# A change to a kernel

A Trainium2 kernel in raw Bass. Each change is traced through the code before it is run; then its result is given, and at the end why.

## The inputs

From the reference program:

~~~python
D_MODEL = 1024
BATCH = 1
SEQ = 512
DEPTH = 2
DEC_BATCH = 1
DEC_SEQ = 64
PAST_LEN = 128
CHUNK = 64
N_META = 16
N_AB = (DEPTH + 1) // 2
N_POOL = DEPTH // 2
A_HEADS = 4
A_DK = 128
A_DV = 128
A_KW = A_HEADS * A_DK
A_VW = A_HEADS * A_DV
B_HEADS = 4
B_DH = 128
B_QW = B_HEADS * B_DH
IDX_HEADS = 4
IDX_DIM = 64
TOPK_MAX = 256
Q_BLOCK = 128
MIX_W = A_VW + B_QW
IN_SPLITS = (A_KW, A_KW, A_VW, A_VW, B_QW, B_DH, B_DH, IDX_HEADS * IDX_DIM, IDX_DIM, IDX_HEADS)
IN_COLS = sum(IN_SPLITS)
ROPE_THETA = 500000.0
ROT_FRAC = 4
POOL_WINDOWS = (2, 4, 8, 16)
POOL_GROUP = D_MODEL // len(POOL_WINDOWS)
POOL_HIST = max(POOL_WINDOWS) - 1
D_FF = 2816
RMS_EPS = 1e-6
NEG_BIG = -1e30
kernel_name = 'hybrid_streaming_hgrn2_dsa_pool_step'
_drawn_inputs = setup_inputs
def setup_inputs(seed: int = 0) -> dict:
    key = jax.random.key(seed)
    ks = jax.random.split(key, 25)
    f32 = jnp.float32
    def nrm(k, shape, scale=1.0):
        return jax.random.normal(k, shape, f32) * scale
    def gain(k, shape):
        return 1.0 + 0.05 * jax.random.normal(k, shape, f32)
    return {
        'x_prompt': nrm(ks[0], (BATCH, SEQ, D_MODEL)),
        'x_sample': nrm(ks[1], (DEC_BATCH, DEC_SEQ, D_MODEL)),
        'cache_k': nrm(ks[2], (N_AB, DEC_BATCH, PAST_LEN, B_DH)),
        'cache_v': nrm(ks[3], (N_AB, DEC_BATCH, PAST_LEN, B_DH)),
        'cache_ki': nrm(ks[4], (N_AB, DEC_BATCH, PAST_LEN, IDX_DIM)),
        'state_hgrn': nrm(ks[5], (N_AB, DEC_BATCH, A_HEADS, A_DK, A_DV), 0.5),
        'state_pool': nrm(ks[6], (N_POOL, DEC_BATCH, POOL_HIST, D_MODEL)),
        'meta_tokens': nrm(ks[7], (N_META, D_MODEL)),
        'norm_ffn1': gain(ks[8], (DEPTH, D_MODEL)),
        'ffn1_wg': nrm(ks[9], (DEPTH, D_MODEL, D_FF), D_MODEL ** -0.5),
        'ffn1_wu': nrm(ks[10], (DEPTH, D_MODEL, D_FF), D_MODEL ** -0.5),
        'ffn1_wd': nrm(ks[11], (DEPTH, D_FF, D_MODEL), D_FF ** -0.5),
        'norm_mix': gain(ks[12], (DEPTH, D_MODEL)),
        'norm_ffn2': gain(ks[13], (DEPTH, D_MODEL)),
        'ffn2_wg': nrm(ks[14], (DEPTH, D_MODEL, D_FF), D_MODEL ** -0.5),
        'ffn2_wu': nrm(ks[15], (DEPTH, D_MODEL, D_FF), D_MODEL ** -0.5),
        'ffn2_wd': nrm(ks[16], (DEPTH, D_FF, D_MODEL), D_FF ** -0.5),
        'ab_w_in': nrm(ks[17], (N_AB, D_MODEL, IN_COLS), D_MODEL ** -0.5),
        'ab_w_out': nrm(ks[18], (N_AB, MIX_W, D_MODEL), MIX_W ** -0.5),
        'hgrn_lb_logits': nrm(ks[19], (N_AB, A_KW), 0.5),
        'hgrn_out_norm': gain(ks[20], (N_AB, A_VW)),
        'attn_q_norm': gain(ks[21], (N_AB, B_DH)),
        'attn_k_norm': gain(ks[22], (N_AB, B_DH)),
        'pool_w': nrm(ks[23], (N_POOL, len(POOL_WINDOWS), POOL_GROUP, POOL_GROUP), POOL_GROUP ** -0.5),
        'pool_scale': gain(ks[24], (N_POOL, D_MODEL)),
    }
def setup_inputs(seed=0):
    import zlib
    import numpy as np
    out = dict(_drawn_inputs(seed))
    spreads = {}
    factors = {'state_hgrn': 6.342,
     'hgrn_out_norm': 3.187,
     'attn_q_norm': 8.0,
     'norm_ffn2': 3.29,
     'pool_scale': 4.641}
    for name, (base, spread) in spreads.items():
        noise = np.random.default_rng([zlib.crc32(name.encode()), seed]).standard_normal(out[name].shape)
        drawn = base * np.exp(spread * noise) if base else spread * noise
        out[name] = __import__('jax').numpy.asarray(drawn.astype(out[name].dtype))
    for name, factor in factors.items():
        out[name] = (out[name] * factor).astype(out[name].dtype)
    return out
~~~

## The kernel

This version passes the check below. Parts that the changes do not touch are left out, as marked.

~~~python
from contextlib import ExitStack
import numpy as np
import concourse.bass as bass
from concourse import mybir
F32 = mybir.dt.float32
F16 = mybir.dt.float16
BF16 = mybir.dt.bfloat16
U32 = mybir.dt.uint32
AXIS_X = mybir.AxisListType.X
ACT = mybir.ActivationFunctionType
ALU = mybir.AluOpType
P = 128
# ... lines 13 to 17 left out
NT = N_PROMPT + N_SAMPLE
HALF = NT // 2
SMP0, TAIL0 = MAIN, MAIN + N_SAMPLE
DC = D_MODEL // P
FC = D_FF // P
HEADS, DH = 4, 128
IDX_HEADS, IDX_DIM = 4, 64
# ... lines 25 to 33 left out
FFN_UNITS = FC + DC
# ... lines 35 to 37 left out
QW = DC // 2 * P
STEP_W, MIX_W = 4 * QW, 7 * QW
WSLOT = 8 * QW
# ... lines 41 to 51 stand in the diff
VW = DH + IDX_HEADS
TILES = 5
ROWS = [P, P, P, P, N_SAMPLE + TAIL]
# ... lines 55 to 61 left out
LOAD0 = {0: 0, 1: FFN_UNITS, 2: FFN_UNITS + IN_UNITS}
LOAD0[3] = LOAD0[2] + FFN_UNITS
LOAD0[5] = LOAD0[3] + FFN_UNITS
# ... lines 65 to 67 left out
def build(nc, d):
    with ExitStack() as ctx:
        def sb(name, shape, dt=F32):
            return ctx.enter_context(nc.sbuf_tensor(name, shape, dt))
        def sem(name):
            return ctx.enter_context(nc.semaphore(name))
        resid = sb("resid", [P, DC, NT])
        BIG = 42240
# ... lines 76 to 87 left out
        wmax, _, wexp, wdown, wscale, wback = (scales[:, 72 + 2 * i:74 + 2 * i] for i in range(6))
# ... lines 89 to 101 left out
        ones = sb("ones", [P, P])
# ... lines 103 to 106 left out
        ARENA = BIG - PREP0
        arena = big[:, PREP0:BIG]
        W16_0 = ARENA - 2 * MIX_W
        w16 = arena[:, W16_0:ARENA].bitcast(F16).rearrange("p (b a n) -> p b a n", b=2, a=2)
        HN = (FC + 2) * NT
        hid_half = arena[:, 0:HN].rearrange("p (s n) -> p s n", n=HALF)
        hid = arena[:, 0:HN].rearrange("p (s n) -> p s n", n=NT)
# ... lines 114 to 121 stand in the diff
            top[0] += n
            assert top[0] <= ARENA, top[0]
            return arena[:, top[0] - n:top[0]]
# ... lines 125 to 130 left out
        w_out = arena[:, 0:OUT_UNITS * DC * P].rearrange("p (u n) -> p u n", u=OUT_UNITS)
# ... lines 132 to 141 left out
        probs = [x.rearrange("p (h n) -> p h n", h=HEADS)
                 for x in (eg[:, 0:HEADS * 528], arena[:, past_w_out:past_w_out + HEADS * 528])]
# ... lines 144 to 181 left out
        assert top[0] <= W16_0
# ... lines 183 to 186 left out
        ps = ctx.enter_context(nc.psum_tensor("ps", [P, 8, 512], F32))
        psf = ps[:, :, :].rearrange("p b n -> p (b n)")
        rnorm_all = psf[:, 6 * 512:6 * 512 + NT]
        junk = [work.bitcast(F16)[:, 0:DN_W], xop.rearrange("p a q c n -> p (a q c n)")[:, 0:DN_W]]
        hall = [ps[:, 7, 304 + part:305 + part] for part in range(2)]
# ... lines 192 to 198 stand in the diff
                bank = 7 - 4 * b
            return ps[:, bank, 300 + b:301 + b]
        def top_half(ap):
# ... lines 202 to 210 left out
        wall_done = sem("wall_done")
        wexp_done, wdown_done = sem("wexp_done"), sem("wdown_done")
        wscale_done = sem("wscale_done")
        wback_done = sem("wback_done")
# ... lines 215 to 222 left out
        rows_done, mix_done, whigh1_done = sem("rows_done"), sem("mix_done"), sem("whigh1_done")
        wlow1_done = sem("wlow1_done")
        prod_done = [sem("prod_done%d" % b) for b in range(2)]
# ... lines 226 to 234 stand in the diff
        resid_done = sem("resid_done")
        square_done = sem("square_done")
        sumsq_zero = sem("sumsq_zero")
# ... lines 238 to 256 left out
        def _(sync):
# ... lines 258 to 268 left out
            def load_first(f):
                for b in range(2):
                    sync.wait_ge(wlow_done, f * FFN_UNITS + b + 1)
                    load(d["w_up"][f], b, b, STEP_W)
            def load_ffn(f, first=True):
                if first:
                    load_first(f)
                with sync.Fori(1, PAIRS) as i:
                    for b in range(2):
                        sync.wait_ge(wlow1_done, 2 * i + b - 1 + f * FC)
                        sync.wait_ge(mix_done, 2 * i + b - 1 + f * FC)
                        load(d["w_up"][f], 2 * i + b, b, STEP_W)
                with sync.Fori(0, DC // 2) as i:
                    for b in range(2):
                        sync.wait_ge(wlow_done, 2 * i + f * FFN_UNITS + FC + b + 1)
                        load(d["w_dn"][f], 2 * i + b, b, FC * P)
            load_ffn(0)
            for b in range(2):
                sync.wait_ge(wlow_done, FFN_UNITS + b + 1)
# ... lines 288 to 297 left out
            with sync.Fori(0, DC) as i:
                sync.wait_ge(resid_done, i + 2 + 5 * DC + 1)
                sync.dma_start(d["y"][:, bass.ds(i, 1), :], resid[:, bass.ds(i, 1), :]).then_inc(s["y_out"], 16)
            sync.wait_ge(s["y_out"], 16 * DC)
        @block.gpsimd
        def _(pool):
# ... lines 304 to 314 left out
            def mix_weights(stage, u, b):
                f = FFN_OF_STAGE[stage]
                if u < 2:
                    pool.wait_ge(rows_done, f * FFN_UNITS + u + 1)
                else:
                    pool.wait_ge(weights_in[b], 16 * ((u + LOAD0[stage]) // 2 + 1))
                    pool.wait_ge(wlow_done, f * FFN_UNITS + u + 1)
# ... lines 322 to 374 left out
            g.tensor_tensor(zf, gate_a, gate_b, ALU.add).then_inc(s["gate_logf"], 1)
# ... lines 376 to 417 left out
            for gi in POOL_SHARE:
                cs, step, k = slice(2 * gi, 2 * gi + 2), 1, 0
                src = ue[:, cs]
                while step < POOL_WINDOWS[gi]:
                    dst = (sums, sums2)[k % 2][:, cs]
                    lo = 2 * step - 1
# ... lines 424 to 434 left out
        def _(act):
# ... lines 436 to 459 left out
            def bound(stage, u, b, width=STEP_W, past_up=False):
                n = u + LOAD0[stage]
                f = FFN_OF_STAGE[stage]
                act.wait_ge(weights_in[b], 16 * ((n - b) // 2 + 1) if isinstance(n, int) else n * 8 + 16 - 8 * b)
                if isinstance(u, int) and u < 2:
                    out = wslot[:, b, STEP_W:WSLOT]
                else:
                    act.wait_ge(rows_done, u + f * FFN_UNITS)
                    out = junk[past_up][:, 0:width]
                a.activation(out, wslot[:, b, 0:width], ACT.Square, accum_out=wmax[:, b:b + 1]).then_inc(rows_done, 1)
            def step_high1(stage, u, b, slot_busy=True):
                f = FFN_OF_STAGE[stage]
                act.wait_ge(wscale_done, u + f * FFN_UNITS + 1)
                if not isinstance(u, int) or u >= 2:
                    act.wait_ge(prod_done[b], (u - b) // 2 * 7 + 7 * PAIRS * f if isinstance(u, int)
                                else (u - b) * 7 // 2 + 7 * PAIRS * f)
                elif slot_busy:
                    act.wait_ge(unit_done, DONE0[stage] - 2 + u + 2 + 1)
                a.activation(w16[:, b, 0, 0:3 * QW], wslot[:, b, QW:STEP_W], ACT.Copy, scale=wscale[:, b:b + 1]) \
                    .then_inc(whigh1_done, 1)
            def step_high2(stage, u, b):
                act.wait_ge(mix_done, u + FFN_OF_STAGE[stage] * FC + 1)
                a.activation(w16[:, b, 0, 3 * QW:MIX_W], wslot[:, b, STEP_W:WSLOT], ACT.Copy,
                             scale=wscale[:, b:b + 1]).then_inc(whigh_done, 1)
            def down_high(stage, u, b):
                f = FFN_OF_STAGE[stage]
                act.wait_ge(wscale_done, u + f * FFN_UNITS + 1)
                if isinstance(u, int) and u < FC + 2:
                    act.wait_ge(prod_done[b], 7 * PAIRS * (f + 1))
                else:
# ... lines 490 to 514 stand in the diff
                a.activation(hid16[:, c, 0], hid[:, c + 2], ACT.Copy, scale=hscale[:, part:part + 1]) \
                    .then_inc(hhigh_done, 1)
            X_FROM = [xf[:, 0:4, 0:HALF], xf[:, 4:8, 0:HALF], tf[:, 0], xf[:, 4:8, HALF:NT], tf[:, 1], tf[:, 2], tf[:, 3]]
            X_READY = [(x_scaled, 16, 0), (x_scaled, 16, 4), (x_mixed, 6, 0), (x_scaled, 16, 12), (x_mixed, 6, 2),
                       (x_mixed, 6, 4), (x_mixed4, 2, 0)]
            def x_highs(f, q):
                ready, each, first = X_READY[q]
                for k in range(2):
                    n = 2 * k + 2 if ready is x_scaled else k + 1
                    act.wait_ge(ready, each * f + first + n)
                    a.activation(xop[:, 0, q, 2 * k:2 * k + 2], X_FROM[q][:, 2 * k:2 * k + 2], ACT.Copy).then_inc(x_high, 1)
            def turn(stage, i, head=()):
# ... lines 527 to 549 stand in the diff
            def first_turn(stage):
                f = FFN_OF_STAGE[stage]
                x_highs(f, 0)
                if stage == 0:
                    step_high1(stage, 1, 1, False)
                x_highs(f, 1)
# ... lines 556 to 572 stand in the diff
                f = FFN_OF_STAGE[stage]
                first_turn(stage)
                with act.Fori(1, HEAD_PAIRS) as i:
                    turn(stage, i)
                turn(stage, HEAD_PAIRS)
                for i in range(HEAD_PAIRS + 1, PAIRS):
                    at = 3 * (i - HEAD_PAIRS - 1)
                    turn(stage, i, range(at, at + 3))
# ... lines 581 to 585 left out
                with act.Fori(0, DC // 2 - 2) as i:
# ... lines 587 to 591 left out
                down_high(stage, FFN_UNITS - 2, 0)
                bound(stage, FFN_UNITS - 1, 1, DN_W, True)
# ... lines 594 to 634 left out
            for n, dst in enumerate((kit, qit[:, 0], qit[:, 1])):
                act.wait_ge(unit_done, U + n + 1)
                a.activation(split(dst), halves(2 * (n % 2)), ACT.Copy).then_inc(s["raw_evac"], 1)
            for t in range(TILES):
                act.wait_ge(s["ai_mm"], t + 1)
                a.activation(va[0:ROWS[t], t], ps[0:ROWS[t], 4 + t % 2, :], ACT.Copy).then_inc(s["ai_evac"], 1)
            n = 0
            for t in range(TILES):
                for h in range(IDX_HEADS):
# ... lines 644 to 646 left out
                    bank = 4 + 2 * (n % 2)
                    a.activation(relu_sc[0:ROWS[t], n % 2, 0:WIDTH[t]],
                                 psf[0:ROWS[t], bank * 512:bank * 512 + WIDTH[t]], ACT.Relu,
                                 scale=IDX_DIM ** -0.5).then_inc(s["relu_done"], 1)
                    n += 1
            act.wait_ge(unit_done, U + 3 + 1)
            a.activation(split(kt), halves(2), ACT.Copy).then_inc(s["raw_evac"], 1)
# ... lines 654 to 661 left out
            for h in range(HEADS):
                act.wait_ge(unit_done, U + 8 + h + 1)
                a.activation(split(zf[:, h]), halves(2 * (h % 2)), ACT.Copy).then_inc(s["raw_evac"], 1)
# ... lines 665 to 668 left out
            a.activation(gate_a, gate_a, ACT.Ln, bias=ones[:, 0:1]).then_inc(s["gate_l1"], 1)
# ... lines 670 to 673 left out
            a.activation(rqs[:, 0:4], ps[:, 4, 0:16].rearrange("p (t h) -> p t h", t=4), ACT.Sqrt, bias=eps[:, 0:1],
                         scale=1.0 / DH)
            a.activation(rqs[0:ROWS[4], 4], ps[0:ROWS[4], 4, 16:20], ACT.Sqrt, bias=eps[0:ROWS[4], 0:1],
                         scale=1.0 / DH).then_inc(s["qroot_done"], 1)
# ... lines 678 to 714 left out
            for t in range(TILES):
# ... lines 716 to 718 left out
                a.activation(kd_tok[0:ROWS[t], t], ps[0:ROWS[t], 6 + t % 2, :], ACT.Copy).then_inc(s["kdt_evac"], 1)
# ... lines 720 to 735 left out
            a.activation(o_root[0:ROWS[4], 16:20], ps[0:ROWS[4], 0, 16:20], ACT.Sqrt, bias=eps[0:ROWS[4], 0:1],
                         scale=1.0 / DH).then_inc(s["oroot_done"], 1)
# ... lines 738 to 779 left out
        def _(dve):
# ... lines 781 to 813 left out
            def x_operands(stage):
# ... lines 815 to 823 left out
                def mix(t, k):
                    lo, hi = slice(2 * k, 2 * k + 2), slice(4 + 2 * k, 6 + 2 * k)
# ... lines 826 to 830 left out
                    v.tensor_tensor(tf[:, t, lo], left, right, ALU.subtract).then_inc(x_mixed, 1)
# ... lines 832 to 862 left out
            def add_one(base, c, b):
                dve.wait_ge(square_done, c + base + 1)
                dve.wait_ge(sumsq_done, c + base)
                v.tensor_tensor(square_sum[:, 0:NT], square_sum[:, 0:NT], square[:, b, :], ALU.add).then_inc(sumsq_done, 1)
            def add_squares(base, i, b):
                add_one(base, i + b, b)
            def update_chunk(stage, unit, c, b, factor):
                dve.wait_ge(unit_done, unit + 2 + 1)
                r = split(resid[:, bass.ds(c, 1), :].rearrange("p a n -> p (a n)"))
                v.scalar_tensor_tensor(r, halves(4 * b), factor, r, ALU.mult, ALU.add).then_inc(resid_done, 1)
# ... lines 873 to 879 left out
            def weight_scale(stage, u, b, step=True):
                n = u + FFN_OF_STAGE[stage] * FFN_UNITS + 1
                dve.wait_ge(wall_done, n + 1 if stage == 2 and isinstance(u, int) and u == 0 else n)
                v.tensor_scalar(wexp[:, b:b + 1].bitcast(U32), wall(stage, u, b, step).bitcast(U32), 1, EXPONENT,
                                ALU.logical_shift_right, ALU.bitwise_and).then_inc(wexp_done, 1)
                dve.wait_ge(wexp_done, n)
                v.tensor_scalar(wdown[:, b:b + 1], wexp[:, b:b + 1], 2.0 ** 51, TINY_ROOT, ALU.mult, ALU.max) \
                    .then_inc(wdown_done, 1)
                dve.wait_ge(wdown_done, n)
                v.reciprocal(wscale[:, b:b + 1], wdown[:, b:b + 1]).then_inc(wscale_done, 1)
            def weight_back(stage, u, b, inv=None):
# ... lines 891 to 893 left out
                v.tensor_scalar(wback[:, b:b + 1], wdown[:, b:b + 1], inv, None, ALU.mult).then_inc(wback_done, 1)
            def step_low1(stage, u, b):
                dve.wait_ge(whigh1_done, u + FFN_OF_STAGE[stage] * FC + 1)
                v.scalar_tensor_tensor(w16[:, b, 1, 0:3 * QW], wslot[:, b, QW:STEP_W], wscale[:, b:b + 1],
                                       w16[:, b, 0, 0:3 * QW], ALU.mult, ALU.subtract).then_inc(wlow1_done, 1)
            def step_low2(stage, u, b):
                dve.wait_ge(whigh_done, u + FFN_OF_STAGE[stage] * FFN_UNITS + 1)
                v.scalar_tensor_tensor(w16[:, b, 1, 3 * QW:MIX_W], wslot[:, b, STEP_W:WSLOT], wscale[:, b:b + 1],
                                       w16[:, b, 0, 3 * QW:MIX_W], ALU.mult, ALU.subtract).then_inc(wlow_done, 1)
            def down_low(stage, u, b):
                dve.wait_ge(whigh_done, u + FFN_OF_STAGE[stage] * FFN_UNITS + 1)
                v.scalar_tensor_tensor(w16[:, b, 1, 0:DN_W], wslot[:, b, 0:DN_W], wscale[:, b:b + 1],
                                       w16[:, b, 0, 0:DN_W], ALU.mult, ALU.subtract).then_inc(wlow_done, 1)
            def first_units(stage):
                for b in range(2):
                    weight_scale(stage, b, b)
# ... lines 910 to 935 stand in the diff
                dve.wait_ge(wback_done, 2 * i + f * FFN_UNITS + 2)
# ... lines 937 to 948 stand in the diff
            def ffn(stage, next_stage=None, last=False):
                f = FFN_OF_STAGE[stage]
                ix = inv_x[:, stage:stage + 1]
                def hidden_part(part):
                    pairs = slice(0, HEAD_PAIRS) if part == 0 else slice(HEAD_PAIRS, PAIRS)
# ... lines 954 to 964 left out
                def hidden_low(c, part):
                    dve.wait_ge(hhigh_done, c + FC * f + 1)
                    v.scalar_tensor_tensor(hid16[:, c, 1], hid[:, c + 2], hscale[:, part:part + 1], hid16[:, c, 0],
# ... lines 968 to 1033 stand in the diff
                weight_scale(stage, FC + 1, 1, step=False)
                hidden_scale(1)
                for c in range(HEAD, FC):
# ... lines 1037 to 1041 left out
                def down_update(u, c, b):
                    dve.wait_ge(wback_done, u + f * FFN_UNITS + 1)
                    dve.wait_ge(part_mm, c + DC * f + 1)
                    r = split(resid[:, bass.ds(c, 1), :].rearrange("p a n -> p (a n)"))
                    v.scalar_tensor_tensor(r, halves(4 * b), wback[:, b:b + 1], r, ALU.mult, ALU.add) \
# ... lines 1047 to 1049 left out
                    v.scalar_tensor_tensor(r, halves(4 * b + 2), wback_last[:, b:b + 1], r, ALU.mult, ALU.add) \
                        .then_inc(resid_done, 1)
                def down_turn(u, c, b, split_next=True, add=True):
# ... lines 1053 to 1081 left out
            v.memset(ones[:], 1.0).then_inc(ones_set, 1)
# ... lines 1083 to 1090 left out
            for c in range(DC):
# ... lines 1092 to 1094 left out
                v.tensor_tensor(square_sum[:, 0:NT], square_sum[:, 0:NT], square[:, c % 2, :], ALU.add).then_inc(sumsq_done, 1)
# ... lines 1096 to 1118 left out
            v.tensor_tensor(lb_shift, lb, lb_e, ALU.add).then_inc(s["lb_done"], 1)
            def rope(x, table, bank):
                link(v.tensor_tensor(x, x, ropes[:, 0], ALU.mult))
                link(v.tensor_tensor(split(act_out[:, 0, :]), halves(bank), split(ropes[:, 1]), ALU.mult))
                v.tensor_tensor(x, x, act_out[:, 0, :], ALU.add).then_inc(s["rope_done"], 1)
# ... lines 1124 to 1252 left out
            for h in range(HEADS + 1):
                if h < HEADS:
                    if h >= 2:
                        dve.wait_ge(s["ospread_mm"], h - 1)
                    v.tensor_tensor(o_diag[h % 2].rearrange("p (t n) -> p t n", t=TILES),
                                    ident[:].rearrange("p (a n) -> p a n", a=1).to_broadcast([P, TILES, P]),
                                    o_rnorm[:, h:20:HEADS].rearrange("p (t a) -> p t a", a=1)
                                    .to_broadcast([P, TILES, P]), ALU.mult).then_inc(s["odiag_done"], 1)
                if h:
                    g = act_out[:, (h - 1) % 2, :]
                    dve.wait_ge(s["ospread_mm"], h)
                    at = (4 + 2 * ((h - 1) % 2)) * 512
# ... lines 1265 to 1268 left out
            for t in range(TILES + 1):
# ... lines 1270 to 1279 left out
                for h in range(HEADS):
# ... lines 1281 to 1283 left out
                    bank = 2 * (h % 2)
# ... lines 1285 to 1297 left out
            def to_ue(c):
# ... lines 1299 to 1301 left out
                for lo, n, dst in ((0, MAIN, PP0), (TAIL0, TAIL, PP0 + MAIN), (SMP0, N_SAMPLE, PS0)):
                    v.scalar_tensor_tensor(ue[:, c, dst:dst + n], resid[:, c, lo:lo + n], gains[:, 4, c:c + 1],
                                           rnorm_all[:, lo:lo + n], ALU.mult, ALU.mult).then_inc(s["ue_done"], 1)
# ... lines 1305 to 1309 left out
            def window_sums(gi):
                cs, step, k = slice(2 * gi, 2 * gi + 2), 1, 0
                src = ue[:, cs]
                while step < POOL_WINDOWS[gi]:
                    dst = bufs[k % 2][:, cs]
                    lo = 2 * step - 1
# ... lines 1316 to 1348 left out
        def _(pe):
            mm = nc.tensor.matmul
# ... lines 1351 to 1359 left out
            def row_total(out, rows, signal):
                mm(out, ones16[:], top_half(rows), start=True, stop=True, skip_group_check=True).then_inc(signal, 1)
            def unit_total(stage, u, b, step=True):
                pe.wait_ge(rows_done, u + FFN_OF_STAGE[stage] * FFN_UNITS + 1)
# ... lines 1364 to 1381 left out
            def product16(bank, w_high, w_low, x_high, x_low, k, n):
                product_part(bank, w_high, x_high, k == 0, False)
                product_part(bank, w_high, x_low, False, False)
                return product_part(bank, w_low, x_high, False, k == n - 1)
            def product_step(b, name, signal, first=False, x_waits=None):
                q, x, at = PRODUCTS[name]
                w = w16[:, b, :, q * QW:(q + 1) * QW].rearrange("p a (c n) -> p a c n", c=DC // 2)
                out = ps[:, 3 * b + at, 0:HALF]
                for c in range(DC // 2):
                    start = c == 0 and name in BEGINS
                    if x_waits and c % 2 == 0:
                        pe.wait_ge(x_high, x_waits[0] + c // 2)
                    mm(out, w[:, 0, c], xop[:, 0, x, c], start=start, stop=False, skip_group_check=True)
                    mm(out, w[:, 1, c], xop[:, 0, x, c], start=False, stop=False, skip_group_check=True)
                    if x_waits and c % 2 == 0:
                        pe.wait_ge(x_waits[1], x_waits[2] + c // 2)
                    last = mm(out, w[:, 0, c], xop[:, 1, x, c], start=False,
                              stop=(c == DC // 2 - 1), skip_group_check=True)
                last.then_inc(signal, 1)
            def ffn(stage, next_stage=None, last_stage=False):
                f = FFN_OF_STAGE[stage]
                n0 = f * FFN_UNITS
# ... lines 1404 to 1421 stand in the diff
                    low, at = (x_low, 12 * f + 2 * x + 1) if x < 6 else (x_low4, 2 * f + 1)
                    product_step(b, name, prod_done[b], x_waits=(14 * f + 2 * x + 1, low, at))
# ... lines 1424 to 1430 stand in the diff
                                if hidden is not None and b == 1:
                                    pe.wait_ge(wexp_done, 2 * i + 2 + n0 + 1)
                                    hidden_total(f, hidden)
                            ready(i, b, name)
                            product_step(b, name, prod_done[b])
                for b, name in ((0, "P1"), (1, "P1"), (0, "P2"), (1, "P2"), (0, "P5"), (1, "P5"), (0, "P3"), (0, "P6"),
                                (1, "P3"), (0, "P7"), (1, "P6"), (0, "P4"), (1, "P7"), (1, "P4")):
                    if name == "P6" and b == 0:
# ... lines 1439 to 1441 left out
                with pe.Fori(1, HEAD_PAIRS) as i:
                    pair(i)
                pair(HEAD_PAIRS, hidden=0)
                pe.wait_ge(hscale_done, 2 * f + 1)
                with pe.Fori(HEAD_PAIRS + 1, PAIRS - 1) as i:
                    pair(i)
                pair(PAIRS - 1, last=True)
                def down(i, b, follow=False, last=False):
                    u = 2 * i + b + FC
                    pe.wait_ge(wlow_done, u + n0 + 2 + 1)
                    pe.wait_ge(resid_done, 2 * i + b + DC * stage + 1)
# ... lines 1453 to 1464 stand in the diff
                            unit_total(next_stage, 0, 0)
                        if c == HEAD and (next_stage or not last):
                            pe.wait_ge(wexp_done, u + n0 + 2)
# ... lines 1468 to 1470 left out
                        bank, k, n = (4 * b, c, HEAD) if c < HEAD else (4 * b + 2, c - HEAD, FC - HEAD)
                        last_mm = product16(bank, w[:, 0, c, :], w[:, 1, c, :], hid16[:, c, 0], hid16[:, c, 1], k, n)
# ... lines 1473 to 1475 left out
                for b in range(2):
                    down(0, b, follow=(b == 0))
                with pe.Fori(1, DC // 2 - 1) as i:
                    for b in range(2):
                        down(i, b)
                for b in range(2):
                    down(DC // 2 - 1, b, last=(b == 1))
                if not last_stage:
# ... lines 1484 to 1489 stand in the diff
            sum_squares(0)
            unit_total(0, 0, 0)
            spread(0)
# ... lines 1493 to 1508 left out
            def exchange(table, src, bank, signal):
                last = product(bank, perms[:, table, :], src, 0, 1)
# ... lines 1511 to 1544 left out
            for t in range(TILES):
                for h in range(IDX_HEADS):
                    if n >= 2:
                        pe.wait_ge(s["relu_done"], n - 1)
                    bank = 4 + 2 * (n % 2)
# ... lines 1550 to 1563 left out
            for n in range(4, 8):
# ... lines 1565 to 1569 left out
                if n == 4:
                    product(6, ones[:], square[:, 0, :], 0, 1).then_inc(s["ksum_mm"], 1)
# ... lines 1572 to 1590 left out
            for n, (kind, hp, h) in enumerate(LEVEL_PASSES):
# ... lines 1592 to 1597 left out
                for t in range(TILES):
# ... lines 1599 to 1604 left out
                    for a in range(2):
# ... lines 1606 to 1609 left out
                        at = (t % 2) * 256 + a * P if t < 4 else a * P
# ... lines 1611 to 1659 left out
            for h in range(HEADS):
# ... lines 1661 to 1665 left out
                at = (4 + 2 * (h % 2)) * 512
# ... lines 1667 to 1669 left out
            def logits(t, heads):
                r = ROWS[t]
                for h in heads:
# ... lines 1673 to 1677 left out
                    bank = 2 * (h % 2)
# ... lines 1679 to 1782 left out
        last = mm(ps[0:ROWS[t], 4, 4 * t + h:4 * t + h + 1], square[:, (h + 1) % 2, t * P:t * P + ROWS[t]],
                  ones[:, 0:1], start=True, stop=True)
# ... lines 1785 to 1803 left out
    return table.astype(np.float32), np.eye(P, dtype=np.float32)[perm]
# ... lines 1805 to 1822 left out
def steps(wg, wu):
    pairs = [units(w).reshape(PAIRS, 2, P, 2, QW) for w in (wg, wu)]
    order = [np.stack([u[:, 1, :, 0], u[:, 0, :, 0], u[:, 0, :, 1], u[:, 1, :, 1]], 2) for u in pairs]
# ... lines 1826 to 1886 left out
~~~

## The check

Each version is built for the chip and then run in the instruction-level simulator with its race detector on. The run must end, and the outputs must be finite and agree with the reference within bounds. A version can fail by a data race, a semaphore race, a deadlock, NaN or inf, wrong values, a read of memory that it has not written, or a refusal by the build. The simulator fills memory that was never written with NaN and refuses most reads of bytes that still belong to an earlier tile.

## Change 1, to the kernel above

~~~diff
--- before.py
+++ after.py
@@ -41,11 +41,11 @@
 PAIRS = FC // 2
 HEAD = 12
 HEAD_PAIRS = HEAD // 2
-FAST = "P1", "P6", "P5", "P2", "P7", "P3", "P4"
+FAST = "P1", "P5", "P6", "P2", "P7", "P3", "P4"
 FIRST = "P1", "P2", "P5", "P3", "P6", "P7", "P4"
 PRODUCTS = {"P1": (0, 0, 0), "P2": (1, 1, 0), "P5": (3, 2, 2), "P3": (6, 3, 2),
             "P6": (4, 4, 1), "P7": (5, 5, 1), "P4": (2, 6, 1)}
-BEGINS = "P1", "P5", "P6"
+BEGINS = "P1", "P5"
 EXPONENT = 0x7F800000
 TINY = 2.0 ** -100
 TINY_ROOT = 2.0 ** -70
@@ -114,8 +114,9 @@
         hid16 = arena[:, 0:HN].bitcast(F16).rearrange("p (s a n) -> p s a n", a=2, n=NT)
         xf = arena[:, HN - DC * NT:HN].rearrange("p (c n) -> p c n", c=DC)
         tf = arena[:, HN - 2 * DC * NT:HN - DC * NT].rearrange("p (q c n) -> p q c n", q=4, c=DC // 2)
-        tmp = arena[:, HN:HN + 8 * HALF].rearrange("p (b q n) -> p b q n", b=2, q=4)
-        assert HN + 8 * HALF <= W16_0
+        hid_pair = arena[:, 0:HN].rearrange("p (s h n) -> p s h n", h=2, n=HALF)
+        tmp = arena[:, HN:HN + 4 * HALF].rearrange("p (b q n) -> p b q n", b=2, q=2)
+        assert HN + 4 * HALF <= W16_0
         act4 = act_out[:, :, :].rearrange("p b (h n) -> p (b h) n", h=2)
         top = [0]
         def take(n):
@@ -192,7 +193,7 @@
         gall = ps[:, 7, 8:14]
         def wall(stage, u, b, step):
             if isinstance(u, int) and u < 2:
-                bank = {0: 4 + b, 2: 3, 3: 7 - 4 * b, 5: 7 - 4 * b}[stage]
+                bank = {0: 3 + 2 * b, 2: 3, 3: 7 - 4 * b, 5: 7 - 4 * b}[stage]
             elif step or isinstance(u, int) and u == FC:
                 bank = 7 - b
             else:
@@ -226,9 +227,10 @@
         p1_done = [sem("p1_done%d" % b) for b in range(2)]
         p5_done = [sem("p5_done%d" % b) for b in range(2)]
         u2_done = [sem("u2_done%d" % b) for b in range(2)]
-        u3_done = [sem("u3_done%d" % b) for b in range(2)]
-        c_done = [sem("c_done%d" % b) for b in range(2)]
+        c12_done = [sem("c12_done%d" % b) for b in range(2)]
+        c22_done = [sem("c22_done%d" % b) for b in range(2)]
         silu1_done, hid1_done = sem("silu1_done"), sem("hid1_done")
+        silu2_done, hid2_done = sem("silu2_done"), sem("hid2_done")
         ones_set = sem("ones_set")
         hid_done = sem("hid_done")
         silu_done = sem("silu_done")
@@ -490,25 +492,43 @@
                     act.wait_ge(unit_done, u - FC + DONE0[stage] + 1)
                 a.activation(w16[:, b, 0, 0:DN_W], wslot[:, b, 0:DN_W], ACT.Copy, scale=wscale[:, b:b + 1]) \
                     .then_inc(whigh_done, 1)
-            def keep_p1(f, i, b, order):
-                act.wait_ge(prod_done[b], 7 * i + 7 * PAIRS * f + order.index("P1") + 1)
-                if b == 1 and not (f == 0 and isinstance(i, int) and i == 0):
-                    act.wait_ge(hid_done, i + PAIRS * f)
-                a.activation(tmp[:, b, 1], ps[:, 3 * b, 0:HALF], ACT.Copy).then_inc(p1_done[b], 1)
+            def later(f, i):
+                return not (f == 0 and isinstance(i, int) and i == 0)
+            def product_of(f, i, b, order, name):
+                act.wait_ge(prod_done[b], 7 * i + 7 * PAIRS * f + order.index(name) + 1)
+            def seed_p1(f, i, b, order):
+                product_of(f, i, b, order, "P1")
+                if later(f, i):
+                    act.wait_ge(hid2_done if b else silu2_done, i + PAIRS * f)
+                a.activation(ps[:, 3 * b + 1, 0:HALF], ps[:, 3 * b, 0:HALF], ACT.Copy).then_inc(p1_done[b], 1)
             def keep_p5(f, i, b, order):
-                act.wait_ge(prod_done[b], 7 * i + 7 * PAIRS * f + order.index("P5") + 1)
-                a.activation(tmp[:, b, 3], ps[:, 3 * b + 2, 0:HALF], ACT.Copy).then_inc(p5_done[b], 1)
+                product_of(f, i, b, order, "P5")
+                if later(f, i):
+                    act.wait_ge(hid_done if b else silu_done, i + PAIRS * f)
+                a.activation(tmp[:, b, 1], ps[:, 3 * b + 2, 0:HALF], ACT.Copy).then_inc(p5_done[b], 1)
+            def keep_u2(f, i, b, order):
+                product_of(f, i, b, order, "P6")
+                if later(f, i):
+                    act.wait_ge(hid_done if b else silu_done, i + PAIRS * f)
+                a.activation(tmp[:, b, 0], ps[:, 3 * b + 1, 0:HALF], ACT.Copy).then_inc(u2_done[b], 1)
             def silu_first(f, i, order):
                 act.wait_ge(wback_done, 2 * i + f * FFN_UNITS + 1)
-                act.wait_ge(prod_done[0], 7 * i + 7 * PAIRS * f + order.index("P2") + 1)
-                if not (f == 0 and isinstance(i, int) and i == 0):
+                product_of(f, i, 0, order, "P2")
+                if later(f, i):
                     act.wait_ge(hid1_done, i + PAIRS * f)
                 a.activation(act4[:, 0], ps[:, 0, 0:HALF], ACT.Silu, scale=wback[:, 0:1]).then_inc(silu1_done, 1)
+            def silu_second(f, i, order):
+                act.wait_ge(wback_done, 2 * i + f * FFN_UNITS + 1)
+                product_of(f, i, 0, order, "P4")
+                if later(f, i):
+                    act.wait_ge(hid2_done, i + PAIRS * f)
+                a.activation(act4[:, 2], ps[:, 1, 0:HALF], ACT.Silu, scale=wback[:, 0:1]).then_inc(silu2_done, 1)
             def silu_rest(f, i):
-                act.wait_ge(c_done[0], i + PAIRS * f + 1)
-                if not (f == 0 and isinstance(i, int) and i == 0):
+                act.wait_ge(c22_done[0], i + PAIRS * f + 1)
+                act.wait_ge(c12_done[0], i + PAIRS * f + 1)
+                if later(f, i):
                     act.wait_ge(hid_done, i + PAIRS * f)
-                a.activation(act4[:, 1:4], tmp[:, 0, 0:3], ACT.Silu, scale=wback[:, 0:1]).then_inc(silu_done, 1)
+                a.activation(act4[:, 1:4:2], tmp[:, 0, 0:2], ACT.Silu, scale=wback[:, 0:1]).then_inc(silu_done, 1)
             def hidden_high(f, c, part):
                 if c >= 2:
                     act.wait_ge(hlow_done, FC * f + c - 1)
@@ -527,23 +547,26 @@
                 f = FFN_OF_STAGE[stage]
                 last_turn = isinstance(i, int) and i == PAIRS - 1
                 step_high1(stage, 2 * i + 1, 1)
-                keep_p1(f, i, 0, FAST)
+                seed_p1(f, i, 0, FAST)
                 step_high2(stage, 2 * i + 1, 1)
                 keep_p5(f, i, 0, FAST)
+                keep_u2(f, i, 0, FAST)
                 bound(stage, 2 * i + 2, 0, DN_W if last_turn else STEP_W)
                 silu_first(f, i, FAST)
                 for c in head[:1]:
                     act.wait_ge(hscale_done, 2 * f + 1)
                     hidden_high(f, c, 0)
+                if not last_turn:
+                    step_high1(stage, 2 * i + 2, 0)
+                seed_p1(f, i, 1, FAST)
                 if last_turn:
                     down_high(stage, FC, 0)
                 else:
-                    step_high1(stage, 2 * i + 2, 0)
-                keep_p1(f, i, 1, FAST)
-                silu_rest(f, i)
-                if not last_turn:
                     step_high2(stage, 2 * i + 2, 0)
                 keep_p5(f, i, 1, FAST)
+                keep_u2(f, i, 1, FAST)
+                silu_second(f, i, FAST)
+                silu_rest(f, i)
                 bound(stage, 2 * i + 3, 1, DN_W if last_turn else STEP_W)
                 for c in head[1:]:
                     hidden_high(f, c, 0)
@@ -556,17 +579,21 @@
                 if stage == 0:
                     step_high2(stage, 1, 1)
                 for b in range(2):
-                    keep_p1(f, 0, b, FIRST)
+                    seed_p1(f, 0, b, FIRST)
                 x_highs(f, 2)
                 x_highs(f, 3)
                 bound(stage, 2, 0)
                 silu_first(f, 0, FIRST)
                 for b in range(2):
                     keep_p5(f, 0, b, FIRST)
-                for q in range(4, 7):
-                    x_highs(f, q)
+                x_highs(f, 4)
+                x_highs(f, 5)
+                keep_u2(f, 0, 0, FIRST)
+                x_highs(f, 6)
+                keep_u2(f, 0, 1, FIRST)
                 bound(stage, 3, 1)
                 step_high1(stage, 2, 0)
+                silu_second(f, 0, FIRST)
                 silu_rest(f, 0)
                 step_high2(stage, 2, 0)
             def ffn(stage, next_stage=None, last=False):
@@ -910,26 +937,14 @@
                     weight_back(stage, b, b, inv_x[:, stage:stage + 1])
                     step_low1(stage, b, b)
                     step_low2(stage, b, b)
-            def sum_u2(f, i, b, order):
-                dve.wait_ge(prod_done[b], 7 * i + 7 * PAIRS * f + order.index("P6") + 1)
-                dve.wait_ge(p1_done[b], i + PAIRS * f + 1)
-                if b == 0 and not (f == 0 and isinstance(i, int) and i == 0):
-                    dve.wait_ge(silu_done, i + PAIRS * f)
-                v.tensor_tensor(tmp[:, b, 0], ps[:, 3 * b + 1, 0:HALF], tmp[:, b, 1], ALU.add).then_inc(u2_done[b], 1)
-            def sum_u3(f, i, b, order):
+            def sum_c22(f, i, b, order):
                 dve.wait_ge(prod_done[b], 7 * i + 7 * PAIRS * f + order.index("P7") + 1)
-                v.tensor_tensor(tmp[:, b, 2], ps[:, 3 * b + 1, 0:HALF], tmp[:, b, 1], ALU.add).then_inc(u3_done[b], 1)
-            def sum_c22(f, i, b):
                 dve.wait_ge(p5_done[b], i + PAIRS * f + 1)
-                dve.wait_ge(u3_done[b], i + PAIRS * f + 1)
-                v.tensor_tensor(tmp[:, b, 2], tmp[:, b, 2], tmp[:, b, 3], ALU.add)
+                v.tensor_tensor(tmp[:, b, 1], ps[:, 3 * b + 1, 0:HALF], tmp[:, b, 1], ALU.add).then_inc(c22_done[b], 1)
             def sum_c12(f, i, b, order):
                 dve.wait_ge(prod_done[b], 7 * i + 7 * PAIRS * f + order.index("P3") + 1)
                 dve.wait_ge(u2_done[b], i + PAIRS * f + 1)
-                v.tensor_tensor(tmp[:, b, 0], ps[:, 3 * b + 2, 0:HALF], tmp[:, b, 0], ALU.add)
-            def sum_c21(f, i, b):
-                dve.wait_ge(prod_done[b], 7 * i + 7 * PAIRS * f + 7)
-                v.tensor_tensor(tmp[:, b, 1], ps[:, 3 * b + 1, 0:HALF], tmp[:, b, 1], ALU.add).then_inc(c_done[b], 1)
+                v.tensor_tensor(tmp[:, b, 0], ps[:, 3 * b + 2, 0:HALF], tmp[:, b, 0], ALU.add).then_inc(c12_done[b], 1)
             def hidden_first(f, i, order):
                 dve.wait_ge(silu1_done, i + PAIRS * f + 1)
                 dve.wait_ge(prod_done[1], 7 * i + 7 * PAIRS * f + order.index("P2") + 1)
@@ -937,12 +952,22 @@
                 h = hid_half[:, bass.ds(4 * i + 4, 1), :].rearrange("p a n -> p (a n)")
                 v.scalar_tensor_tensor(h, ps[:, 3, 0:HALF], wback[:, 1:2], act4[:, 0], ALU.mult, ALU.mult) \
                     .then_inc(hid1_done, 1)
+            def hidden_second(f, i):
+                dve.wait_ge(silu2_done, i + PAIRS * f + 1)
+                dve.wait_ge(prod_done[1], 7 * i + 7 * PAIRS * f + 7)
+                dve.wait_ge(wback_done, 2 * i + f * FFN_UNITS + 2)
+                h = hid_half[:, bass.ds(4 * i + 6, 1), :].rearrange("p a n -> p (a n)")
+                v.scalar_tensor_tensor(h, ps[:, 4, 0:HALF], wback[:, 1:2], act4[:, 2], ALU.mult, ALU.mult) \
+                    .then_inc(hid2_done, 1)
             def hidden_rest(f, i):
                 dve.wait_ge(silu_done, i + PAIRS * f + 1)
-                dve.wait_ge(c_done[1], i + PAIRS * f + 1)
-                v.scalar_tensor_tensor(hid_half[:, bass.ds(4 * i + 5, 3), :], tmp[:, 1, 0:3], wback[:, 1:2], act4[:, 1:4],
+                dve.wait_ge(c22_done[1], i + PAIRS * f + 1)
+                dve.wait_ge(c12_done[1], i + PAIRS * f + 1)
+                v.scalar_tensor_tensor(hid_pair[:, bass.ds(2 * i + 2, 2), 1, :], tmp[:, 1, 0:2], wback[:, 1:2], act4[:, 1:4:2],
                                        ALU.mult, ALU.mult).then_inc(hid_done, 1)
             def hidden_pair_max(f, i):
+                dve.wait_ge(hid1_done, i + PAIRS * f + 1)
+                dve.wait_ge(hid2_done, i + PAIRS * f + 1)
                 dve.wait_ge(hid_done, i + PAIRS * f + 1)
                 v.tensor_reduce(hmax[:, bass.ds(i, 1)], hid_half[:, bass.ds(4 * i + 4, 4), :].rearrange("p a n -> p (a n)"),
                                 AXIS_X, ALU.max, apply_absolute_value=True).then_inc(hpart_done, 1)
@@ -968,66 +993,61 @@
                                            ALU.mult, ALU.subtract).then_inc(hlow_done, 1)
                 def turn(i, head=(), after_max=None):
                     last_turn = isinstance(i, int) and i == PAIRS - 1
-                    sum_c21(f, i - 1, 1)
+                    hidden_second(f, i - 1)
+                    sum_c12(f, i - 1, 1, FAST if not isinstance(i, int) or i > 1 else FIRST)
                     hidden_rest(f, i - 1)
+                    dve.wait_ge(hid1_done, i + PAIRS * f)
+                    dve.wait_ge(hid2_done, i + PAIRS * f)
                     dve.wait_ge(hid_done, i + PAIRS * f)
                     weight_back(stage, 2 * i + 1, 1, ix)
                     step_low1(stage, 2 * i + 1, 1)
-                    sum_u2(f, i, 0, FAST)
+                    step_low2(stage, 2 * i + 1, 1)
+                    sum_c22(f, i, 0, FAST)
                     hidden_pair_max(f, i - 1)
                     if after_max:
                         after_max()
-                    step_low2(stage, 2 * i + 1, 1)
-                    sum_u3(f, i, 0, FAST)
-                    sum_c22(f, i, 0)
+                    if not last_turn:
+                        weight_scale(stage, 2 * i + 2, 0)
+                    sum_c12(f, i, 0, FAST)
                     for c in head[:1]:
                         hidden_low(c, 0)
-                    sum_c12(f, i, 0, FAST)
-                    if not last_turn:
-                        weight_scale(stage, 2 * i + 2, 0)
-                    sum_c21(f, i, 0)
                     if last_turn:
                         weight_scale(stage, FC, 0)
-                        sum_u2(f, i, 1, FAST)
                         down_low(stage, FC, 0)
                     else:
                         step_low1(stage, 2 * i + 2, 0)
-                        sum_u2(f, i, 1, FAST)
                         step_low2(stage, 2 * i + 2, 0)
-                        dve.wait_ge(silu_done, i + PAIRS * f + 1)
+                    sum_c22(f, i, 1, FAST)
+                    hidden_first(f, i, FAST)
+                    if not last_turn:
+                        for done in (silu1_done, silu2_done, silu_done):
+                            dve.wait_ge(done, i + PAIRS * f + 1)
                         weight_back(stage, 2 * i + 2, 0, ix)
-                    hidden_first(f, i, FAST)
-                    sum_u3(f, i, 1, FAST)
-                    sum_c22(f, i, 1)
                     for c in head[1:]:
                         hidden_low(c, 0)
-                    sum_c12(f, i, 1, FAST)
                     if not last_turn:
                         weight_scale(stage, 2 * i + 3, 1)
                 weight_scale(stage, 2, 0)
-                sum_u2(f, 0, 0, FIRST)
-                sum_u3(f, 0, 0, FIRST)
-                sum_c22(f, 0, 0)
                 sum_c12(f, 0, 0, FIRST)
-                sum_c21(f, 0, 0)
-                sum_u2(f, 0, 1, FIRST)
+                sum_c22(f, 0, 0, FIRST)
+                hidden_first(f, 0, FIRST)
+                sum_c22(f, 0, 1, FIRST)
                 step_low1(stage, 2, 0)
-                sum_u3(f, 0, 1, FIRST)
-                sum_c22(f, 0, 1)
-                sum_c12(f, 0, 1, FIRST)
                 step_low2(stage, 2, 0)
-                dve.wait_ge(silu_done, PAIRS * f + 1)
+                for done in (silu1_done, silu2_done, silu_done):
+                    dve.wait_ge(done, PAIRS * f + 1)
                 weight_back(stage, 2, 0, ix)
-                hidden_first(f, 0, FIRST)
                 weight_scale(stage, 3, 1)
-                with dve.Fori(1, HEAD_PAIRS) as i:
+                turn(1)
+                with dve.Fori(2, HEAD_PAIRS) as i:
                     turn(i)
                 turn(HEAD_PAIRS, after_max=lambda: hidden_part(0))
                 hidden_scale(0)
                 for i in range(HEAD_PAIRS + 1, PAIRS):
                     at = 3 * (i - HEAD_PAIRS - 1)
                     turn(i, range(at, at + 3))
-                sum_c21(f, PAIRS - 1, 1)
+                hidden_second(f, PAIRS - 1)
+                sum_c12(f, PAIRS - 1, 1, FAST)
                 hidden_rest(f, PAIRS - 1)
                 hidden_pair_max(f, PAIRS - 1)
                 hidden_part(1)
@@ -1404,18 +1424,22 @@
                 def ready(i, b, name):
                     at = i + PAIRS * f
                     if name == "P1":
+                        pe.wait_ge(wlow1_done, 2 * i + b + f * FC + 1)
+                    if name == "P5":
                         pe.wait_ge(wlow_done, 2 * i + b + n0 + 2 + 1)
-                    first_pair = isinstance(i, int)
-                    if name in BEGINS and not first_pair:
-                        pe.wait_ge((silu1_done if b == 0 else hid1_done) if name == "P1" else c_done[b], at)
-                    if name == "P2":
+                    first_pair = isinstance(i, int) and i == 0
+                    if name == "P1" and not first_pair:
+                        pe.wait_ge(hid1_done if b else silu1_done, at)
+                    if name == "P5" and not first_pair:
+                        pe.wait_ge(c12_done[b], at)
+                    if name in ("P2", "P6"):
                         pe.wait_ge(p1_done[b], at + 1)
                     if name == "P3":
                         pe.wait_ge(p5_done[b], at + 1)
                     if name == "P7":
                         pe.wait_ge(u2_done[b], at + 1)
                     if name == "P4":
-                        pe.wait_ge(u3_done[b], at + 1)
+                        pe.wait_ge(c22_done[b], at + 1)
                 def first_step(b, name):
                     ready(0, b, name)
                     x = PRODUCTS[name][1]
@@ -1424,7 +1448,7 @@
                 def pair(i, hidden=None, last=False):
                     for b in range(2):
                         for name in FAST:
-                            if last and b == 1 and name == "P6":
+                            if last and b == 1 and name == "P5":
                                 unit_total(stage, FC, 0)
                             if name == "P4" and not last:
                                 unit_total(stage, 2 * i + 2 + b, b)
@@ -1453,12 +1477,14 @@
                     w = w16[:, b, :, 0:DN_W].rearrange("p a (c n) -> p a c n", c=FC)
                     if follow:
                         pe.wait_ge(silu1_done, PAIRS * (f + 1))
-                        pe.wait_ge(c_done[0], PAIRS * (f + 1))
+                        pe.wait_ge(silu2_done, PAIRS * (f + 1))
                     for c in range(FC):
                         if follow:
                             if c == 5:
                                 hidden_total(f, 1)
                             pe.wait_ge(hlow_done, FC * f + c + 1)
+                        if c == 3 and follow:
+                            pe.wait_ge(hid1_done, PAIRS * (f + 1))
                         if c == 3 and not last:
                             unit_total(stage, u + 1, 1 - b, step=False)
                         if c == 3 and last and next_stage:
@@ -1484,6 +1510,8 @@
                     sum_squares(stage + 1)
             pe.wait_ge(ones_set, 4)
             pe.wait_ge(ident_in, 16)
+            for bank in (1, 4):
+                mm(ps[:, bank, 0:HALF], ones[:], ones[:, 0:1].to_broadcast([P, HALF]), start=True, stop=True)
             mm(ps[:, 7, 0:2], ones[:], ones[:, 0:2], start=True, stop=True).then_inc(unit_done, 2)
             pe.wait_ge(gmax_done, 1)
             mm(gall, ones[:], gmax, start=True, stop=True).then_inc(gall_done, 1)
~~~

### Trace

1. Inventory, in diff order.
   - FAST becomes P1, P5, P6, P2, P7, P3, P4. P6 leaves BEGINS.
   - `hid_pair` is added; `tmp` shrinks to two quarters per b.
   - The stage-0 wall banks become 3 and 5.
   - u3_done and c_done go; c12_done, c22_done, silu2_done and hid2_done come.
   - ACT: `seed_p1` copies bank 3b to bank 3b+1. New `keep_u2` and `silu_second`; `silu_rest` strided; both turn orders altered.
   - DVE: `sum_c22` and `sum_c12` read PSUM once each. New `hidden_second`; `hidden_rest` strided; turn reordered, turn(1) peeled.
   - PE: new waits in `ready`, last unit_total before P5, down waits, prelude matmuls in banks 1 and 4.

2. Algebra. Bank 3b holds P1, then P1+P2. Bank 3b+1 starts as P1, and P6, P7, P4 accumulate there: U2=P1+P6, U3=U2+P7, C21=U3+P4. tmp[b,0] keeps U2 and gains P5+P3, giving C12. tmp[b,1] keeps P5 and gains U3, giving C22. Removed code formed the same sums. Destinations: C11 at half slot 4i+4, C21 at 4i+6, and `hid_pair[:, ds(2i+2,2), 1]` is half slots 4i+5 and 4i+7, matching act4 slots 1 and 3. The tensor operands of `hidden_rest` are all [P,2,HALF]. Values agree.

3. Does P6 with start=False add to the seed? The Trainium skill (PSUM page) says ACT writes do not change has_written, and a matmul without first_mm adds only where the bit is set. Before stage 0, `for bank in (1, 4)` writes columns 0:HALF with start=True, setting those bits. A later start in bank 1 or 4 would clear the whole bank's bits. Printed walls use 3 and 5 (stage 0), 3 (stage 2), 7 and 3 (stages 3, 5), 7-b for steps, 7-4b for down units; hall and gall are in 7. The old stage-0 u=0 wall sat in bank 4, and that line moved it. None clears 1 or 4.

4. Later stages. Down products use 4b and the pair beside it; `halves(4 * b)` covers banks 0,1 and 4,5. A full product with start at k==0 sets 0:HALF again. The mixer puts starts into bank 4 (for example `ps[0:ROWS[t], 4, 4 * t + h...]`), but `update_chunk` reads halves(4*b) after it, so full products rewrite those columns. The banks of sum_squares are left out; rnorm_all is in 6 and 7. The printed lines show no clear of 1 or 4 between.

5. Seed against old readers. b=0: seed waits silu2_done >= i+11f, and silu_second waits P4. b=1: seed waits hid2_done, whose producer waits the seventh product. Earlier readers keep_u2 and sum_c22 gate P7 and P4. At i=0 of a later f, x operands need all resid updates, so down reads are over. P6 waits p1_done >= at+1. No collision there.

6. Other banks. P1 waits silu1_done or hid1_done; both P2 and P6 wait for the seed's read. P5 waits c12_done, after keep_p5 and P3. `first_pair` now requires i == 0, so pair(6) and pair(10) take the waits. For pair 10 the counts are 10+11f; the producers have reached pair 9. P3 waits p5_done, P7 u2_done, P4 c22_done.

7. Weights. P1 waits wlow1_done 2i+b+22f+1. low1 covers 0:3*QW, quarters 0, 1, 2, namely P1, P2, P4. P5 is second in FAST and waits the full wlow_done, before P6, P7, P3 use quarters 4, 5, 6. FIRST runs P2 before P5, quarter 1, also covered.

8. SBUF reuse. keep_p5 and keep_u2 wait silu_done (b=0) or hid_done (b=1), the last tmp readers. act4 slots 0, 2 and {1,3} are guarded by hid1, hid2 and hid. weight_back for b=0 waits all three silu counts; for b=1 it waits all three hid counts. These hold.

9. Can the first pair cycle? PE: P1a P1b P2a P2b P5a P5b P3a P6a P3b P7a P6b P4a P7b P4b. ACT seeds both before bound 2, then keeps both P5s, x highs 4 and 5, keep_u2(0), x highs 6, keep_u2(1). P6a needs x 4, P7a x 5 and u2[0], P6b nothing later, P4a x 6 and c22[0]. bound(3) now follows P6b; the unit_total(3) line is left out, and only a place before P6b would close a cycle. DVE takes c12(0), c22(0), hidden_first, c22(1), then low1(2), whose high waits only P4a. It proceeds.

10. Middle turn, i=5. DVE finishes pair 4, makes both lows of unit 11, then c22(0), whose P7 needs ACT keep_u2(0), issued earlier. weight_scale(12) needs the unit_total before P4a and bound(12), which precedes silu_first. high1(12) needs prod_done[0]=42; P4a has c22[0]. ACT then seeds b=1: P1b has low1(11), hid1=5, hid2=5. high2(12) feeds low2(12). keep_u2(1) releases P7b, then c22(1). silu_rest has c22[0] and c12[0], then bound(13) feeds unit_total(13). No cycle.

11. Last turn, i=10. unit_total(FC) is before P5b; bound(22) precedes the b=1 seed on ACT, and P1b runs before it. down_high(22) needs prod_done[0]=77 and that scale; c12(0) came first. Down: silu1 and silu2 at 11 free banks 0 and 1; at c=3 the wall in bank 3 waits hid1_done. Bank 2 begins at c=12, behind hlow_done, which follows c12[0]. Banks 4 and 5 come after all hlow.

12. Legality: `tmp` shrinks, each DVE op has at most one PSUM input, ACT writes fp32 PSUM, and ones is set before the prelude. Forecast: a pass is expected. The riskiest access is P6 accumulating on the ACT seed, closed by the prelude matmuls, the moved wall banks and p1_done; left-out bank use is the residual doubt.

Verdict before the run: it passes the check (chance of passing: 77 in 100).

### Result

The version passed the check. It also gave the right result on a Trainium2 chip.

## Why change 1 passed

A near version failed with a data race:

~~~text
PsumBankConflict: PSUM bank conflict (core 0): PE WRITE(ps) and the earlier DVE READ(ps) both use PSUM bank 3, partitions 0-31, and nothing orders them: the earlier instruction is DVE instruction #291 and engine PE is only synchronized with DVE instructions through #290.
[cut]
~~~

From that version to this one:

~~~diff
--- before.py
+++ after.py
@@ -194,5 +194,5 @@
         def wall(stage, u, b, step):
             if isinstance(u, int) and u < 2:
-                bank = {0: 4 + b, 2: 3, 3: 7 - 4 * b, 5: 7 - 4 * b}[stage]
+                bank = {0: 3 + 2 * b, 2: 3, 3: 7 - 4 * b, 5: 7 - 4 * b}[stage]
             elif step or isinstance(u, int) and u == FC:
                 bank = 7 - b
@@ -1425,4 +1425,6 @@
                     at = i + PAIRS * f
                     if name == "P1":
+                        pe.wait_ge(wlow1_done, 2 * i + b + f * FC + 1)
+                    if name == "P5":
                         pe.wait_ge(wlow_done, 2 * i + b + n0 + 2 + 1)
                     first_pair = isinstance(i, int) and i == 0
@@ -1482,4 +1484,6 @@
                                 hidden_total(f, 1)
                             pe.wait_ge(hlow_done, FC * f + c + 1)
+                        if c == 3 and follow:
+                            pe.wait_ge(hid1_done, PAIRS * (f + 1))
                         if c == 3 and not last:
                             unit_total(stage, u + 1, 1 - b, step=False)
@@ -1508,7 +1512,5 @@
             pe.wait_ge(ident_in, 16)
             for bank in (1, 4):
-                for lo in range(0, HALF, P):
-                    n = min(P, HALF - lo)
-                    mm(ps[:, bank, lo:lo + n], ones[:], ones[:, 0:n], start=True, stop=True)
+                mm(ps[:, bank, 0:HALF], ones[:], ones[:, 0:1].to_broadcast([P, HALF]), start=True, stop=True)
             mm(ps[:, 7, 0:2], ones[:], ones[:, 0:2], start=True, stop=True).then_inc(unit_done, 2)
             pe.wait_ge(gmax_done, 1)
~~~

The closest place is the first down unit of the FFN. In `down(0, 0, follow=True)` at `c == 3`, `unit_total(stage, u + 1, 1 - b, step=False)` writes the wall for b=1, bank 7-4=3. `hidden_first` of pair 10 reads `ps[:, 3, 0:HALF]` on DVE. The added `pe.wait_ge(hid1_done, PAIRS * (f + 1))` asks for 11(f+1), a count only that read supplies.

No other printed wait covers it. `silu1_done` and `silu2_done` come from ACT. The `hlow_done` count at c=3 is 22f+4, met in turn 8. The last P4 of b=1 waits `c22_done[1]`, which `sum_c22` raises, and `hidden_first` is the next DVE instruction.

The near version lacks that wait. Its message gives a PE write and a DVE read in bank 3, with DVE instruction #291 unordered and PE synchronized through #290. Likely #290 is that `sum_c22` and #291 that `hidden_first`; the message does not name them. The Trainium skill's PSUM page states the rule: two engines on one bank and quadrant must be ordered, even at different columns.

The P6 accumulation holds by the prelude starts in banks 1 and 4, the stage-0 wall for u=0 moved off bank 4, and `p1_done`. A failure from the lack of these is not shown.

The trace in hindsight. The forecast was right. Step 11 holds the deciding line: "at c=3 the wall in bank 3 waits hid1_done". It does not show that no other wait covers the read.

Step 9 is false in "whose high waits only P4a": `step_high1` also has `act.wait_ge(wscale_done, ...)`, already supplied by `weight_scale(2)`. Step 10 says P1b has "hid2=5": P1 waits only `hid1_done` at 5 there; the `hid2_done` wait is in `seed_p1`.

Steps 3, 4 and 9 rested partly on left-out lines: the banks of other starts and the place of the unit total for unit 3. The pass shows no deadlock in this build, and values within bounds.

To carry over. When a PSUM read moves to a later place or another engine, check each small total that shares its bank, and find a wait on a count raised by that very read or by a later compute instruction of its engine, rather than by the instruction before it.
